# A change to a kernel

A Trainium2 kernel in raw Bass. Each change is traced through the code before it is run; then its result is given, and at the end why.

## The inputs

From the reference program:

~~~python
D_MODEL = 1024
BATCH = 1
SEQ = 1024
DEPTH = 2
PLE_DIM = 256
HEAD_DIM = 128
A_HEADS = D_MODEL // HEAD_DIM
A_WIDTH = A_HEADS * HEAD_DIM
B_HEADS = D_MODEL // HEAD_DIM
B_WIDTH = B_HEADS * HEAD_DIM
MIX_HEADS = A_HEADS + B_HEADS
EVEN_WIDTH = A_WIDTH + B_WIDTH
EVEN_IN = 3 * A_WIDTH + 3 * B_WIDTH + 2 * B_HEADS + EVEN_WIDTH
LRU_WIDTH = 2 * D_MODEL
LRU_BLOCKS = 16
LRU_BLOCK = LRU_WIDTH // LRU_BLOCKS
LRU_C = 8.0
CONV_WIDTH = 4
CHUNK = 64
N_EVEN = (DEPTH + 1) // 2
N_ODD = DEPTH // 2
EPS = 1e-6
kernel_name = "hybrid_hgrn2_gdn_rglru_trunk"
_drawn_inputs = setup_inputs
def setup_inputs(seed: int = 0) -> dict:
    key = jax.random.key(seed)
    ks = jax.random.split(key, 24)
    f32 = jnp.float32
    nrm = lambda k, shp: jax.random.normal(k, shp, f32)
    dt = jnp.exp(jax.random.uniform(ks[7], (N_EVEN, B_HEADS), f32,
                                    minval=float(np.log(1e-3)), maxval=float(np.log(1e-1))))
    a_base = jax.random.uniform(ks[18], (N_ODD, LRU_WIDTH), f32, minval=0.9, maxval=0.999)
    sig = a_base ** (1.0 / LRU_C)
    return {
        "x": nrm(ks[0], (BATCH, SEQ, D_MODEL)),
        "p": nrm(ks[1], (DEPTH, BATCH, SEQ, PLE_DIM)),
        "even_norm": 1.0 + 0.02 * nrm(ks[2], (N_EVEN, D_MODEL)),
        "even_w_in": nrm(ks[3], (N_EVEN, D_MODEL, EVEN_IN)) * D_MODEL ** -0.5,
        "hgrn_lb_logits": 0.5 * nrm(ks[4], (N_EVEN, A_WIDTH)),
        "gdn_conv_w": nrm(ks[5], (N_EVEN, CONV_WIDTH, 3 * B_WIDTH)) * CONV_WIDTH ** -0.5,
        "gdn_a_log": jnp.log(jax.random.uniform(ks[6], (N_EVEN, B_HEADS), f32, minval=1.0, maxval=16.0)),
        "gdn_dt_bias": dt + jnp.log(-jnp.expm1(-dt)),
        "even_head_norm": 1.0 + 0.02 * nrm(ks[8], (N_EVEN, EVEN_WIDTH)),
        "even_w_out": nrm(ks[9], (N_EVEN, EVEN_WIDTH, D_MODEL)) * EVEN_WIDTH ** -0.5,
        "odd_norm": 1.0 + 0.02 * nrm(ks[10], (N_ODD, D_MODEL)),
        "odd_w_in": nrm(ks[11], (N_ODD, D_MODEL, 2 * LRU_WIDTH)) * D_MODEL ** -0.5,
        "lru_conv_w": nrm(ks[12], (N_ODD, CONV_WIDTH, LRU_WIDTH)) * CONV_WIDTH ** -0.5,
        "lru_conv_b": 0.01 * nrm(ks[13], (N_ODD, LRU_WIDTH)),
        "lru_w_a": nrm(ks[14], (N_ODD, LRU_BLOCKS, LRU_BLOCK, LRU_BLOCK)) * LRU_BLOCK ** -0.5,
        "lru_b_a": 0.01 * nrm(ks[15], (N_ODD, LRU_WIDTH)),
        "lru_w_x": nrm(ks[16], (N_ODD, LRU_BLOCKS, LRU_BLOCK, LRU_BLOCK)) * LRU_BLOCK ** -0.5,
        "lru_b_x": 0.01 * nrm(ks[17], (N_ODD, LRU_WIDTH)),
        "lru_lambda": jnp.log(sig) - jnp.log1p(-sig),
        "odd_w_out": nrm(ks[19], (N_ODD, LRU_WIDTH, D_MODEL)) * LRU_WIDTH ** -0.5,
        "ple_norm": 1.0 + 0.02 * nrm(ks[20], (DEPTH, D_MODEL)),
        "ple_gate_w": nrm(ks[21], (DEPTH, D_MODEL, D_MODEL)) * D_MODEL ** -0.5,
        "ple_proj_w": nrm(ks[22], (DEPTH, PLE_DIM, D_MODEL)) * (0.5 * PLE_DIM ** -0.5),
        "final_norm": 1.0 + 0.02 * nrm(ks[23], (D_MODEL,)),
    }
def setup_inputs(seed=0):
    import zlib
    import numpy as np
    out = dict(_drawn_inputs(seed))
    spreads = {}
    factors = {'even_norm': 2.706,
     'even_head_norm': 5.336,
     'odd_norm': 6.074,
     'lru_b_a': 64.0,
     'lru_b_x': 45.023,
     'ple_norm': 64.0,
     'final_norm': 8.466,
     'lru_conv_b': 8.0}
    for name, (base, spread) in spreads.items():
        noise = np.random.default_rng([zlib.crc32(name.encode()), seed]).standard_normal(out[name].shape)
        drawn = base * np.exp(spread * noise) if base else spread * noise
        out[name] = jnp.asarray(drawn.astype(out[name].dtype))
    for name, factor in factors.items():
        out[name] = (out[name] * factor).astype(out[name].dtype)
    return out
~~~

## The kernel

This version passes the check below. Parts that the changes do not touch are left out, as marked.

~~~python
from contextlib import ExitStack
import concourse.bass as bass
from concourse import mybir
F32 = mybir.dt.float32
F32R = mybir.dt.float32r
U8 = mybir.dt.uint8
ACT = mybir.ActivationFunctionType
ALU = mybir.AluOpType
P = 128
HALF = 512
CHUNK = 128
LEVELS = 7
EPS = 1e-6
TAPS = 4
PAD = TAPS - 1
class Step:
    def __init__(self, sem, per_turn):
        self.sem, self.per_turn = sem, per_turn
    def at(self, turn, n):
        return turn * self.per_turn + n
def after(eng, step, turn, n):
    eng.wait_ge(step.sem, step.at(turn, n))
def spread(pieces, amounts):
    sums = [min(sum(amounts[:n + 1]), pieces) for n in range(len(amounts))]
    return sums[:-1] + [pieces]
def build_trunk(nc, x_in, p_in, even_norm, even_w_in, lb_logits, gdn_conv_w, gdn_a_log, gdn_dt_bias,
# ... lines 27 to 29 left out
    _, T, D = x_in.shape
    KD = D // P
    NC = T // CHUNK
    HC = NC // 2
    HEADS = D // P
    BLOCKS = lru_w_a.shape[1]
    KP = p_in.shape[3] // P
    AW = HEADS * P
    GATE0 = 6 * AW + 2 * HEADS
    assert T == 2 * HALF and KD == 8 and NC == 8 and HEADS == 8 and BLOCKS == 2 * HEADS and KP == 2
    with ExitStack() as ctx:
        def sb(name, shape, dt=F32):
            return ctx.enter_context(nc.sbuf_tensor(name, shape, dt))
        def sem(name):
            return ctx.enter_context(nc.semaphore(name))
        def step(name, per_turn):
            return Step(sem(name), per_turn)
# ... lines 47 to 55 left out
        zb = sb("zb", [P, 3, PAD + T + 1])
# ... lines 57 to 71 left out
        masks = sb("masks", [P, 2 * LEVELS + 1, P], U8)
        tiny = sb("tiny", [P, 4])
        dense = [ctx.enter_context(nc.psum_tensor(f"dense{i}", [P, HALF], F32)) for i in range(4)]
        work = [ctx.enter_context(nc.psum_tensor(f"work{i}", [P, HALF], F32)) for i in range(4)]
        def half(t, h):
            return t[:, h * HALF:(h + 1) * HALF]
        def chunk(t, c):
            return t[:, c * CHUNK:(c + 1) * CHUNK]
        def in_half(bank, c):
            return bank[:, (c % HC) * CHUNK:(c % HC + 1) * CHUNK]
        q_a, f_a, v_a, gate_a, k_a = (za[:, n, :] for n in range(5))
        q_b, k_b, v_b = (cv[:, n, :] for n in range(3))
        raw = [zb[:, n, PAD:PAD + T] for n in range(3)]
        tiles8 = [za[:, n, :] for n in range(5)] + [cv[:, n, :] for n in range(3)]
        C_CONV, C_HEAD, C_NORM, C_LB = 0, TAPS * 3 * HEADS, TAPS * 3 * HEADS + 2 * HEADS, P - HEADS
        C_ODD = P
        C_TAIL = 2 * P
        NORMS = [C_NORM, C_TAIL + 8, C_TAIL, C_TAIL + 16, C_TAIL + 24]
        def pairs(i):
            return head_cols[:, :, :].rearrange("p a c -> p (a c)")[:, i * BLOCKS:(i + 1) * BLOCKS]
        def squares(n, k):
            return raw[k % 2] if n in (2, 4) else (w1, w2)[k % 2][:, :]
        MADE = 6 + 6 * LEVELS + 2
        made = step("constants_made", 0)
        cleared = step("padding_cleared", 0)
        small_in = step("small_inputs_loaded", 0)
        vec_in = step("vectors_loaded", 0)
        vec_turned = step("vectors_turned", 0)
        vec_kept = step("vectors_kept", 0)
        vec_ready = step("vector_work_done", 0)
        x_loaded = step("x_loaded", 0)
        x_turned = step("x_turned", 0)
        x_kept = [step(f"x_half{h}_kept", 0) for h in range(2)]
        masks_ready = step("masks_ready", 0)
        split_begun = step("split_begun", 0)
        select_begun = step("select_begun", 0)
# ... lines 108 to 110 left out
        dense_ready = step("dense_ready", 0)
        taken = [step(f"dense_taken{n}", 0) for n in range(2)]
        norm_squared = step("norm_squared", KD)
        norm_summed = step("norm_summed", KD)
        norm_rooted = step("norm_rooted", 2)
# ... lines 116 to 139 left out
        o_scaled = [step("hgrn_output_scaled", 3), step("gdn_output_scaled", 3)]
        y_high = [step("hgrn_y_high", 1), step("gdn_y_high", 1)]
        y_ready = [step("hgrn_y_ready", 1), step("gdn_y_ready", 1)]
        b_cols = step("gdn_columns", 5)
        b_conv = step("gdn_convolved", 3 * TAPS)
        b_silu = step("gdn_silu", 4)
# ... lines 146 to 197 left out
        def proj(u, n):
            return [("P", u, i) for i in range(n)]
        def outp(u, kind="O"):
            return [(kind, u, n) for n in range(KD)]
        class DenseStep:
            def __init__(self, what, pair, tile, nth, rank):
                self.what, self.pair, self.tile, self.nth, self.rank = what, pair, tile, nth, rank
                self.pieces = 2 if what[0] in "OV" else 2 * KD
        class Plan:
            def __init__(self, pair, *windows):
                self.steps, self.tiles, self.final, self.uses, self.windows = [], [], [], [0, 0], []
                for window in windows:
                    pieces = []
                    for what in window:
                        s = self.add(what, pair)
                        pieces += [(s, k) for k in range(s.pieces)]
                        pair = 1 - pair
                    self.windows.append(pieces)
                self.pair = pair
            def add(self, what, pair):
                kind, _, n = what
                for _ in range(KP if kind == "J" and n == 0 else 1 if n == 0 or kind in "PG" else 0):
                    self.tiles.append(what)
                    self.final.append(0)
                s = DenseStep(what, pair, len(self.tiles) - 1, self.uses[pair], len(self.steps))
                self.uses[pair] += 1
                self.steps.append(s)
                for t in range(KP if kind == "J" else 1):
                    self.final[s.tile - t] = s.rank
                return s
        def before(*plans):
            found, off = [], 0
            for plan in reversed(plans):
                off += len(plan.steps)
                found += [f - off for f in reversed(plan.final)]
            return found[1], found[0]
        class Place:
            def __init__(self, plan, step0, tile0, use0, turn=0, looped=False, layer=None):
                self.plan, self.step0, self.tile0, self.use0, self.turn = plan, step0, tile0, use0, turn
                self.looped, self.layer = looped, layer
            def ready(self, rank):
                return self.turn * (len(self.plan.steps) if self.looped else 0) + (self.step0 + rank + 1)
            def taken(self, s):
                return self.turn * (self.plan.uses[s.pair] if self.looped else 0) + (self.use0[s.pair] + s.nth + 1)
            def split(self, tile):
                return self.turn * self.loop_tiles() + (self.tile0 + tile + 1)
            def loop_tiles(self):
                return len(self.plan.tiles) if self.looped else 0
            def slot(self, tile):
                return (self.tile0 + tile) % 2
            def end(self):
                p = self.plan
                return (self.step0 + len(p.steps), self.tile0 + len(p.tiles),
                        [self.use0[i] + p.uses[i] for i in range(2)])
        EVEN_N, ODD_N = 4, 2
        TURNS = BLOCKS // 2
        def turns_of(place, n, count, layer):
            def windows(first, last):
                ahead, m = [] if last else proj(0, n), n - n // 4
                now, late = proj(1, n), [] if first else outp(1, "V")
                return [now[:m] + late + now[m:], ahead[:m] + outp(0) + ahead[m:]]
# ... lines 259 to 264 left out
            def at(turn):
                if isinstance(turn, int) and turn == 0:
                    return Place(first, *start, layer=layer)
                if isinstance(turn, int):
                    k = turn
                    return Place(last, step0 + k * len(loop.steps), tile0 + k * len(loop.tiles),
                                 [use0[i] + k * loop.uses[i] for i in range(2)], layer=layer)
                return Place(loop, step0, tile0, use0, turn, looped=True, layer=layer)
            tail = Place(Plan(last.pair, outp(1)), *at(count - 1).end(), layer=layer)
            return at, tail, (first, loop, last)
        PRE_EVEN = Place(Plan(0, [("R", 0, 0)] + proj(0, EVEN_N)), 0, 0, [0, 0], layer="even")
        EVEN, EVEN_TAIL, EVEN_PLANS = turns_of(PRE_EVEN, EVEN_N, HEADS, "even")
        def behind(place, steps, layer=None):
            return Place(Plan(place.plan.pair, steps), *place.end(), layer=layer)
        PLE_STEPS = [("J", 0, n) for n in range(KD)] + [("G", 0, n) for n in range(KD)]
        PLE0 = behind(EVEN_TAIL, PLE_STEPS)
        PRE_ODD = behind(PLE0, proj(0, ODD_N), "odd")
        ODD, ODD_TAIL, ODD_PLANS = turns_of(PRE_ODD, ODD_N, TURNS, "odd")
        PLE1 = behind(ODD_TAIL, PLE_STEPS)
        def turns(eng, count, body):
            body(0)
            with eng.Fori(1, count - 1) as turn:
                body(turn)
            body(count - 1)
        FILLS_A = [24] + [4] * 8 + [4, 4, 4, 6, 6]
        FILLS_B = [6, 6, 24, 3, 3] + [1] * 13 + [1] * 15 + [3, 3, 4]
        FILLS_L = [16, 16, 4, 2, 2, 4, 4]
        class Filler:
            def __init__(self, place, window, weights, piece, done):
                self.pieces = place.plan.windows[window]
                self.upto = spread(len(self.pieces), weights)
                self.at = self.point = 0
                self.place, self.piece, self.done = place, piece, done
            def __call__(self):
                while self.at < self.upto[self.point]:
                    s, k = self.pieces[self.at]
                    if self.piece:
                        self.piece(s, k, self.place)
                    if self.done and k == s.pieces - 1:
                        self.done(s, self.place)
                    self.at += 1
                self.point += 1
            def finish(self):
                assert self.point == len(self.upto) and self.at == len(self.pieces)
        block = ctx.enter_context(nc.Block())
        @block.sync
        def _(sp):
            def load_rows(src, slot, at):
                n = src.shape[0]
                sp.dma_start(w1[at:at + n, slot * P:(slot + 1) * P], src).then_inc(vec_in.sem, 16)
# ... lines 315 to 323 left out
            load_rows(final_norm.rearrange("(m q) -> m q", q=P), 2, 24)
            sp.dma_start(tiny[0:HEADS, 1:2], gdn_a_log.rearrange("a (h b) -> (a h) b", b=1)).then_inc(small_in.sem, 16)
            sp.dma_start(tiny[0:HEADS, 2:3], gdn_dt_bias.rearrange("a (h b) -> (a h) b", b=1)).then_inc(small_in.sem, 16)
            def load(src, before, width=P):
                if before is not None:
                    sp.wait_ge(w_split.sem, before)
                dst = w_stage[:, :] if len(src.shape) == 2 else w_stage[:, :].rearrange("p (k n) -> p k n", n=P)
                sp.dma_start(dst, src).then_inc(w_in.sem, 16)
            def columns(w, at):
                return w[:, at].rearrange("(k p) n -> p k n", p=P)
# ... lines 334 to 341 left out
            def even_columns(u, n, head):
                return w_even[:, bass.ds(starts[u][n] + head * P, P)].rearrange("(k p) n -> p k n", p=P)
            def odd_columns(u, n, turn):
                at = n * BLOCKS * P + u * P
                return odd_w_in[0][:, bass.ds(at + turn * (2 * P), P)].rearrange("(k p) n -> p k n", p=P)
            for n in range(EVEN_N):
                load(even_columns(0, n, 0), 1 + n)
            def even_turn(turn):
                place = EVEN(turn)
                for t, (kind, u, n) in enumerate(place.plan.tiles):
                    if kind == "P":
                        load(even_columns(u, n, turn + 1 if u == 0 else turn), place.split(t - 1))
                    else:
                        load(even_w_out[0][bass.ds(turn * P + (AW - P if kind == "V" else 0), P), :],
                             place.split(t - 1))
            turns(sp, HEADS, even_turn)
            load(even_w_out[0][AW + (HEADS - 1) * P:AW + HEADS * P, :], EVEN_TAIL.split(-1))
            def load_ple(i, place):
                sp.dma_start(cv[:, 0:2, :].rearrange("p a b -> p (a b)").rearrange("p (c q) -> p c q", q=KP * P),
                             p_in[i, 0].rearrange("(c t) q -> t c q", t=P)).then_inc(p_loaded.sem, 16)
                for n in range(KP):
                    load(ple_proj_w[i][n * P:(n + 1) * P, :], place.split(n - 1))
                for n in range(KD):
                    load(ple_gate_w[i][:, n * P:(n + 1) * P].rearrange("(k p) n -> p k n", p=P), place.split(KP + n - 1))
            sp.wait_ge(y_ready[1].sem, HEADS)
            load_ple(0, PLE0)
            def load_gates(turn, u):
                sp.dma_start(w1[:, :].rearrange("p (a b) -> p a b", b=P)[:, 2 * u, :],
                             lru_w_a[0][bass.ds(turn * 2 + u, 1)].rearrange("g i j -> i (g j)")).then_inc(l_in[u].sem, 16)
                sp.dma_start(w1[:, :].rearrange("p (a b) -> p a b", b=P)[:, 2 * u + 1, :],
                             lru_w_x[0][bass.ds(turn * 2 + u, 1)].rearrange("g i j -> i (g j)")).then_inc(l_in[u].sem, 16)
# ... lines 373 to 396 left out
                sp.dma_start(out[0, c * P:(c + 1) * P, :], (w1, w2)[c % 2][:, :]).then_inc(stored[c % 2].sem, 16)
            for n in range(2):
                sp.wait_ge(stored[n].sem, 16 * NC // 2)
        @block.gpsimd
        def _(pool):
            build = zb[:, :, :].rearrange("p a b -> p (a b)")[:, 0:(2 * LEVELS + 1) * P].rearrange("p (a b) -> p a b", b=P)
            count = [0]
            def link(ins):
                count[0] += 1
                ins.then_inc(made.sem, 1)
                pool.wait_ge(made.sem, count[0])
            pool.memset(w_stage[:, :], 0.0).then_inc(cleared.sem, 1)
            link(pool.memset(ones[:, :], 1.0))
            link(pool.memset(ident[:, :], 0.0))
            link(pool.affine_select(out=ident[:, :], in_=ident[:, :], compare_op=ALU.not_equal, fill=1.0,
                                    base=0, pattern=[[-1, P]], channel_multiplier=1))
            link(pool.memset(upper[:, :], 1.0))
            link(pool.affine_select(out=upper[:, :], in_=upper[:, :], compare_op=ALU.is_ge, fill=0.0,
                                    base=0, pattern=[[1, P]], channel_multiplier=-1))
            link(pool.memset(build[:, :, :], 0.0))
            for l in range(LEVELS):
                b = 1 << l
                n = P // (2 * b)
                right = build[:, l, :].rearrange("p (n two b) -> p n two b", two=2, b=b)[:, :, 1, :]
                left = build[:, LEVELS + l, :].rearrange("p (n two b) -> p n two b", two=2, b=b)[:, :, 0, :]
                for v, off in ((right, 0), (left, b)):
                    link(pool.memset(v, 1.0))
                    link(pool.affine_select(out=v, in_=v, compare_op=ALU.is_ge, fill=0.0, base=-off,
                                            pattern=[[-2 * b, n], [0, b]], channel_multiplier=1))
                    link(pool.affine_select(out=v, in_=v, compare_op=ALU.is_ge, fill=0.0, base=off + b - 1,
                                            pattern=[[2 * b, n], [0, b]], channel_multiplier=-1))
            link(pool.tensor_copy(build[:, 2 * LEVELS, :], ident[:, :]))
            pool.memset(tiny[:, 0:1], EPS).then_inc(made.sem, 1)
            assert count[0] + 1 == MADE
            def split(slot, loaded, used):
                pool.wait_ge(w_in.sem, loaded)
                if used is not None:
                    pool.wait_ge(dense_ready.sem, used)
                pool.sem_inc(split_begun.sem, 1)
                pool.tensor_scalar(w_high[:, slot, :], w_stage[:, :], 1.0, 0.0, ALU.mult, ALU.add)\
                    .then_inc(w_split_high.sem, 1)
            def rest(slot, n):
                pool.wait_ge(w_split_high.sem, n)
                pool.tensor_tensor(w_low[:, slot, :], w_stage[:, :], w_high[:, slot, :].bitcast(F32),
                                   ALU.subtract).then_inc(w_split.sem, 1)
            def tile(place, t, used):
                slot = place.slot(t)
                split(slot, place.turn * (16 * place.loop_tiles()) + 16 * (place.tile0 + t + 2), used)
                rest(slot, place.split(t))
            def tiles(place, *plans):
                back, final = before(*plans), place.plan.final
                for t in range(len(final)):
                    tile(place, t, place.ready(final[t - 2] if t >= 2 else back[t]))
            tile(PRE_EVEN, 0, None)
            tile(PRE_EVEN, 1, None)
            for n in range(1, EVEN_N):
                tile(PRE_EVEN, 1 + n, n)
            def all_tiles(pre, count, at, plans, tail):
                first, loop, last = plans
                assert before(first) == before(loop)
                turns(pool, count, lambda turn: tiles(at(turn), pre if isinstance(turn, int) and turn == 0 else loop))
                tiles(tail, last)
# ... lines 459 to 464 left out
        def _(pe):
            def three(out_, wh, wl, xh_, xl_, first, last):
                pe.matmul(out_, wh, xh_, start=first, stop=False)
                pe.matmul(out_, wh, xl_, start=False, stop=False)
                return pe.matmul(out_, wl, xh_, start=False, stop=last)
            turn_now = [0]
            def free(s, place):
                if isinstance(place.turn, int) and place.taken(s) < 2:
                    return
                pe.wait_ge(taken[s.pair].sem, place.taken(s) - 1)
            def piece(s, n_piece, place):
                kind, u, n = s.what
# ... lines 477 to 496 left out
                    r.then_inc(dense_ready.sem, 1)
            def norm_sum(n, k):
                after(pe, norm_squared, n, k + 1)
                for h in range(2):
                    r = pe.matmul(work[h][:, :], ones[:, :], half(squares(n, k), h), start=k == 0, stop=k == KD - 1)
                r.then_inc(norm_summed.sem, 1)
            def turn_all(src, banks, st):
                for c in range(NC):
                    r = pe.transpose(in_half(banks[c // HC], c), chunk(src, c), ident[:, :])
                    if c % HC == HC - 1:
                        r.then_inc(st.sem, 1)
            pe.wait_ge(vec_in.sem, 16 * 12)
            pe.wait_ge(made.sem, MADE)
            for i, n in enumerate((P, P, 32)):
                r = pe.transpose(work[0][:, i * P:i * P + n], w1[0:n, i * P:(i + 1) * P], ident[0:n, 0:n])
            r.then_inc(vec_turned.sem, 1)
            pe.wait_ge(x_loaded.sem, 16 * NC)
            for k in range(KD + 2):
                if k < KD:
                    for h in range(2):
                        if k >= 2:
                            pe.wait_ge(x_kept[h].sem, k - 1)
                        for c in range(HC):
                            r = pe.transpose(in_half(dense[2 * (k % 2) + h], c),
                                             tiles8[h * HC + c][:, k * P:(k + 1) * P], ident[:, :])
# ... lines 522 to 524 left out
                if k >= 2:
                    norm_sum(0, k - 2)
            pre = PRE_EVEN.plan.steps
            pe.wait_ge(w_split.sem, 1)
            for h in range(2):
# ... lines 530 to 551 left out
            def head_sum(u, turn, sq):
                for h in range(2):
                    after(pe, o_kept[u], turn, 2 * h + 2)
                    pe.matmul(work[2 + h][:, :], ones[:, :], half(sq, h), start=True, stop=True)\
                        .then_inc(o_summed[u].sem, 1)
            def hgrn(turn, fill):
# ... lines 558 to 600 left out
                fill()
            def gdn(turn, fill):
                fill()
                for i in range(2):
# ... lines 605 to 660 left out
                for c in range(NC):
# ... lines 662 to 664 left out
                    else:
# ... lines 666 to 668 left out
                        after(pe, c_r, turn, c)
                    pe.matmul(work[1][:, 0:P], chunk(w3, c), chunk(v_b, c), start=True, stop=True).then_inc(c_v.sem, 1)
                    fill()
                    after(pe, c_vn, turn, c + 1)
# ... lines 673 to 686 left out
            def lru(u, turn, fill):
                fill()
                after(pe, l_in[u], turn, 32)
                after(pe, l_conv[u], turn, TAPS)
                blocks = w1[:, :].rearrange("p (a b) -> p a b", b=P)
                for i in range(2):
                    for h in range(2):
                        r = pe.matmul(work[2 * i + h][:, :], blocks[:, 2 * u + i, :], half(cv[:, 0, :], h),
                                      start=True, stop=True)
                    r.then_inc(l_gates[u].sem, 1)
                for _ in FILLS_L[1:]:
                    fill()
            def even_turn(turn):
                turn_now[0] = turn
                f = Filler(EVEN(turn), 0, FILLS_A, piece, None)
                hgrn(turn, f)
                f.finish()
                f = Filler(EVEN(turn), 1, FILLS_B, piece, None)
                gdn(turn, f)
                f.finish()
# ... lines 707 to 748 left out
            def odd_turn(turn):
                turn_now[0] = turn
                for u in range(2):
                    f = Filler(ODD(turn), u, FILLS_L, piece, None)
                    lru(u, turn, f)
                    f.finish()
# ... lines 755 to 768 left out
        def _(act):
            eps = tiny[:, 0:1]
            turn_now = [0]
            def evac(s, place):
# ... lines 773 to 788 left out
                act.activation(half(dst, 0), dense[2 * pair][:, :], ACT.Copy)\
                    .then_inc((lz_ready if odd else z_ready)[u].sem, 1)
                act.activation(half(dst, 1), dense[2 * pair + 1][:, :], ACT.Copy).then_inc(taken[pair].sem, 1)
            def norm_root(n):
                for h in range(2):
                    after(act, norm_summed, n, KD)
                    act.activation(half(w3, h), work[h][:, :], ACT.Sqrt, bias=eps, scale=1.0 / D)\
                        .then_inc(norm_rooted.sem, 1)
            def square(n, k):
                if k >= 2:
                    after(act, norm_summed, n, k - 1)
                act.activation(squares(n, k), x[:, k, :], ACT.Square).then_inc(norm_squared.sem, 1)
            def norm(n, split=True):
                norm_root(n)
                if split:
                    for k in range(KD):
                        after(act, norm_scaled, n, k + 1)
                        act.activation(xh[:, k, :], (w1, w2)[k % 2][:, :], ACT.Copy).then_inc(norm_high.sem, 1)
# ... lines 807 to 832 left out
            act.wait_ge(small_in.sem, 32)
            act.activation(tiny[0:HEADS, 3:4], tiny[0:HEADS, 1:2], ACT.Exp).then_inc(l_lam.sem, 1)
            act.wait_ge(dense_ready.sem, 1)
            dt = tiny[0:HEADS, 2:3]
# ... lines 837 to 839 left out
            for h in range(2):
                act.activation(w1[0:HEADS, h * HALF:(h + 1) * HALF], dense[h][0:HEADS, :], ACT.Abs, bias=dt)\
                    .then_inc(row_step.sem, 1)
                act.activation(w2[0:HEADS, h * HALF:(h + 1) * HALF], dense[h][0:HEADS, :], ACT.Relu, bias=dt)\
                    .then_inc(row_step.sem if h == 0 else taken[0].sem, 1)
            act.wait_ge(row_step.sem, 5)
            act.activation(w1[0:HEADS, :], w1[0:HEADS, :], ACT.Exp, scale=-1.0).then_inc(row_step.sem, 1)
# ... lines 847 to 854 left out
            def head_out(u, turn, o, sq):
                for h in range(2):
                    after(act, mixed[u], turn, h + 1)
                    bank = work[(0, 2)[u] + h]
                    act.activation(half(o, h), bank[:, :], ACT.Copy).then_inc(o_kept[u].sem, 1)
                    act.activation(half(sq, h), bank[:, :], ACT.Square).then_inc(o_kept[u].sem, 1)
                for h in range(2):
                    after(act, o_summed[u], turn, h + 1)
                    act.activation(half(sq, h), work[2 + h][:, :], ACT.Sqrt, bias=eps, scale=1.0 / P)\
                        .then_inc(o_rooted[u].sem, 1)
            def round_y(u, turn, o, st, high):
                after(act, st, turn, st.per_turn)
                act.activation(yh[:, u, :], o, ACT.Copy).then_inc(high.sem, 1)
            def hgrn(turn, fill):
# ... lines 869 to 871 left out
                act.activation(f_a, f_a, ACT.Sigmoid).then_inc(a_gates.sem, 1)
                act.activation(gate_a, gate_a, ACT.Silu).then_inc(a_gates.sem, 1)
                fill()
                fill()
# ... lines 876 to 878 left out
                            after(act, a_turned, turn, h + 1)
                            act.activation(half(v_a, h), work[h][:, :], ACT.Copy).then_inc(a_values.sem, 1)
                    fill()
                for h in range(2):
                    after(act, a_turned, turn, 2 + h + 1)
                    act.activation(half(k_a, h), work[h][:, :], ACT.Copy).then_inc(a_keys.sem, 1)
                fill()
                fill()
                fill()
                after(act, a_state, turn, HC)
                head_out(0, turn, q_a, f_a)
                fill()
                round_y(0, turn, q_a, o_scaled[0], y_high[0])
                fill()
            def gdn(turn, fill):
                for m in range(2):
                    after(act, b_conv, turn, TAPS * (m + 1))
                    act.activation(cv[:, m, :], cv[:, m, :], ACT.Silu).then_inc(b_silu.sem, 1)
                    after(act, b_silu, turn, m + 1)
                    act.activation(raw[m], cv[:, m, :], ACT.Square).then_inc(b_squared.sem, 1)
                for i in range(2):
                    for h in range(2):
                        after(act, b_summed, turn, 2 * i + h + 1)
                        act.activation(half(raw[i], h), work[2 * i + h][:, :], ACT.Sqrt, bias=eps)\
                            .then_inc(b_rooted.sem, 1)
                fill()
                fill()
                after(act, b_conv, turn, 3 * TAPS)
                act.activation(v_b, v_b, ACT.Silu).then_inc(b_silu.sem, 1)
                act.activation(zg[:, :], zg[:, :], ACT.Silu).then_inc(b_silu.sem, 1)
                after(act, b_normed, turn, 4)
                after(act, b_spread, turn, 1)
                for h in range(2):
                    act.activation(half(raw[0], h), work[h][:, :], ACT.Exp).then_inc(b_decay.sem, 1)
                act.activation(w1[:, :].rearrange("p (c t) -> p c t", t=P), wide(ident, NC), ACT.Copy)\
                    .then_inc(b_ident.sem, 1)
                act.activation(w3[:, :].rearrange("p (c t) -> p c t", t=P), wide(ident, NC), ACT.Copy)\
                    .then_inc(b_ident.sem, 1)
                fill()
                after(act, b_diff, turn, NC + 2)
                act.activation(raw[2], raw[2], ACT.Exp).then_inc(b_exp.sem, 1)
                act.activation(head_cols[:, 2, :], head_cols[:, 0, :], ACT.Exp).then_inc(b_exp.sem, 1)
                act.activation(head_cols[:, 3, :], head_cols[:, 3, :], ACT.Exp).then_inc(b_exp.sem, 1)
                fill()
                fill()
                for l in range(LEVELS):
                    if l:
                        for h in range(2):
                            after(act, b_u, turn, 2 * l + h + 1)
                            act.activation(half(w2, h), work[2 * h][:, :], ACT.Copy).then_inc(b_ukept.sem, 1)
                        fill()
                    fill()
                for c in range(NC):
                    if c:
                        fill()
                    after(act, c_v, turn, c + 1)
                    act.activation(chunk(w2, c), work[1][:, 0:P], ACT.Copy).then_inc(c_vn.sem, 1)
                    fill()
                head_out(1, turn, q_b, raw[0])
                fill()
                round_y(1, turn, q_b, o_scaled[1], y_high[1])
                fill()
                fill()
            def even_turn(turn):
                turn_now[0] = turn
                for w, (unit, weights) in enumerate(((hgrn, FILLS_A), (gdn, FILLS_B))):
                    f = Filler(EVEN(turn), w, weights, None, evac)
                    unit(turn, f)
                    f.finish()
            def wide(t, n):
                a = t[:, :]
                return bass.AP(a.tensor, a.offset, [list(a.ap[0]), [0, n], [1, P]])
            turns(act, HEADS, even_turn)
            def ple(i, tail, place, n_norm):
                for k in range(KD):
                    row = tail.plan.steps[k]
                    act.wait_ge(taken[row.pair].sem, tail.taken(row))
                    square(n_norm, k)
                    if k == 1:
# ... lines 958 to 960 left out
                def keep(n):
                    pair = place.plan.steps[n].pair
                    act.wait_ge(dense_ready.sem, place.ready(n))
                    act.activation(half(tiles8[n], 0), dense[2 * pair][:, :], ACT.Copy).then_inc(p_proj.sem, 1)
                    act.activation(half(tiles8[n], 1), dense[2 * pair + 1][:, :], ACT.Copy).then_inc(taken[pair].sem, 1)
                norm_root(n_norm)
                for k in range(KD):
# ... lines 968 to 970 left out
                for n in range(KD + 1):
                    if n < KD:
# ... lines 973 to 978 left out
                        act.activation(half(g, 0), dense[2 * pair][:, :], ACT.Sigmoid).then_inc(p_gate.sem, 1)
                        act.activation(half(g, 1), dense[2 * pair + 1][:, :], ACT.Sigmoid).then_inc(taken[pair].sem, 1)
                    if n:
                        after(act, p_added, i, n)
# ... lines 983 to 987 left out
            def lru(u, turn, fill):
# ... lines 989 to 1002 left out
                act.activation(za[:, 2, :], za[:, 2, :], ACT.Sqrt).then_inc(l_root[u].sem, 1)
                act.activation(za[:, u, :], za[:, u, :], ACT.Silu).then_inc(l_silu[u].sem, 1)
                for _ in range(4):
                    fill()
                round_y(u, turn, za[:, 3, :], l_vec[u], l_high[u])
                fill()
            def odd_turn(turn):
                for u in range(2):
                    f = Filler(ODD(turn), u, FILLS_L, None, evac)
                    lru(u, turn, f)
                    f.finish()
# ... lines 1014 to 1024 left out
        def _(dve):
            def evac(s, place):
                kind, u, n = s.what
                if kind not in "OV":
                    return
                pair = s.pair
                dve.wait_ge(dense_ready.sem, place.ready(s.rank))
                dve.tensor_tensor(half(x[:, n, :], 0), dense[2 * pair][:, :], half(x[:, n, :], 0), ALU.add)
                dve.tensor_tensor(half(x[:, n, :], 1), dense[2 * pair + 1][:, :], half(x[:, n, :], 1), ALU.add)\
                    .then_inc(taken[pair].sem, 1)
            def norm_start(n):
                for h in range(2):
                    after(dve, norm_rooted, n, h + 1)
                    dve.reciprocal(half(w3, h), half(w3, h)).then_inc(norm_inverse.sem, 1)
                after(dve, norm_inverse, n, 2)
            def norm(n):
                norm_start(n)
                def low(k):
                    after(dve, norm_high, n, k + 1)
                    dve.tensor_tensor(xl[:, k, :], (w1, w2)[k % 2][:, :], xh[:, k, :].bitcast(F32), ALU.subtract)\
                        .then_inc(norm_low.sem, 1)
                for k in range(KD):
                    if k >= 2:
                        after(dve, norm_low, n, k - 1)
                    dve.scalar_tensor_tensor(out=(w1, w2)[k % 2][:, :], in0=x[:, k, :],
                                             scalar=cols[:, NORMS[n] + k:NORMS[n] + k + 1], in1=w3[:, :],
                                             op0=ALU.mult, op1=ALU.mult).then_inc(norm_scaled.sem, 1)
                    if k:
                        low(k - 1)
                low(KD - 1)
            build = zb[:, :, :].rearrange("p a b -> p (a b)")[:, 0:(2 * LEVELS + 1) * P].rearrange("p (a b) -> p a b", b=P)
            dve.wait_ge(made.sem, MADE)
            dve.tensor_copy(masks[:, :, :], build).then_inc(masks_ready.sem, 1)
            dve.wait_ge(masks_ready.sem, 1)
            dve.memset(zb[:, :, 0:PAD], 0.0).then_inc(masks_ready.sem, 1)
            for k in range(KD):
                dve.wait_ge(x_turned.sem, 2 * k + 2)
                dve.tensor_copy(half(x[:, k, :], 1), dense[2 * (k % 2) + 1][:, :]).then_inc(x_kept[1].sem, 1)
            for h in range(2):
                dve.wait_ge(x_kept[h].sem, KD)
            norm(0)
            dve.wait_ge(vec_kept.sem, 1)
            lb = cols[:, C_LB:C_LB + HEADS]
            dve.tensor_tensor(lows[:, 0, :], lb, lb, ALU.subtract).then_inc(vec_ready.sem, 1)
            dve.wait_ge(l_lam.sem, 1)
            dve.reciprocal(lows[:, 2, :], lows[:, 1, :]).then_inc(vec_ready.sem, 1)
            dve.wait_ge(vec_ready.sem, 2)
            dve.tensor_tensor(lows[:, 0, :], lows[:, 1, :], lows[:, 2, :], ALU.mult).then_inc(vec_ready.sem, 1)
            dve.wait_ge(vec_ready.sem, 3)
            dve.tensor_tensor(lows[:, 2, :], lows[:, 0, :], lows[:, 0, :], ALU.subtract).then_inc(vec_ready.sem, 1)
            dve.wait_ge(vec_ready.sem, 4)
            dve.tensor_scalar(lows[:, 3, :], lows[:, 2, :], -1.0, 1.0, ALU.mult, ALU.add).then_inc(vec_ready.sem, 1)
            dve.wait_ge(l_lam.sem, 5)
# ... lines 1078 to 1082 left out
            dve.wait_ge(l_lam.sem, 6)
            dve.tensor_scalar(tiny[0:HEADS, 3:4], tiny[0:HEADS, 3:4], -1.0, None, ALU.mult).then_inc(vec_ready.sem, 1)
            dve.wait_ge(vec_ready.sem, 8)
            dve.memset(w3[0:HEADS, :], 1.0).then_inc(row_vec.sem, 1)
# ... lines 1087 to 1090 left out
            dve.wait_ge(row_vec.sem, 3)
            dve.tensor_scalar(w1[0:HEADS, :], w1[0:HEADS, :], tiny[0:HEADS, 3:4], None, ALU.mult).then_inc(row_vec.sem, 1)
            dve.wait_ge(row_vec.sem, 4)
            dve.tensor_tensor_scan(out=rows[0:HEADS, :], data0=w3[0:HEADS, :], data1=w1[0:HEADS, :], initial=0.0,
                                   op0=ALU.mult, op1=ALU.add).then_inc(row_vec.sem, 1)
            def select(out_, mask, data):
                dve.sem_inc(select_begun.sem, 1)
                return dve.copy_predicated(out_, mask, data)
            def over_chunks(n_mask, n, b=None):
                m = masks[:, n_mask, :]
                if b is not None:
                    m = m.rearrange("p (n two b) -> p n two b", two=2, b=b)[:, :, 1, :]
                dims = [list(d) for d in m.ap]
                return bass.AP(m.tensor, m.offset, [dims[0], [0, n]] + dims[1:])
            def by_blocks(t, b):
                return t.rearrange("p (n two b) -> p n two b", two=2, b=b)
            def repeat(v, b):
                dims = [list(d) for d in v.ap]
                return bass.AP(v.tensor, v.offset, dims[:-1] + [[0, b]])
            def head_out(u, turn, o, sq, gate, g_col, fill):
                after(dve, o_rooted[u], turn, 2)
                dve.reciprocal(sq, sq).then_inc(o_scaled[u].sem, 1)
                after(dve, o_scaled[u], turn, 1)
                dve.scalar_tensor_tensor(out=o, in0=o, scalar=g_col, in1=sq, op0=ALU.mult, op1=ALU.mult)\
                    .then_inc(o_scaled[u].sem, 1)
                after(dve, o_scaled[u], turn, 2)
                dve.tensor_tensor(o, o, gate, ALU.mult).then_inc(o_scaled[u].sem, 1)
                fill()
                after(dve, y_high[u], turn, 1)
                dve.tensor_tensor(yl[:, u, :], o, yh[:, u, :].bitcast(F32), ALU.subtract).then_inc(y_ready[u].sem, 1)
                fill()
            def convolve_start(turn):
                uc = unit_cols[:, 1, :]
                taps = cols[:, C_CONV:C_CONV + TAPS * 3 * HEADS].rearrange("p (f j) -> p f j", j=HEADS)
                dve.tensor_copy(uc[:, 0:3 * TAPS], taps[:, :, bass.ds(turn, 1)].rearrange("p f j -> p (f j)"))\
                    .then_inc(b_cols.sem, 1)
                dve.tensor_copy(uc[:, 12:13], cols[:, bass.ds(turn + C_HEAD + HEADS, 1)]).then_inc(b_cols.sem, 1)
                dve.tensor_copy(head_cols[:, 0:2, :],
                                gcols[:, :, :, bass.ds(turn, 1)].rearrange("p a c h -> p a (c h)")).then_inc(b_cols.sem, 1)
                after(dve, b_cols, turn, 3)
            def convolve(turn, m):
                uc = unit_cols[:, 1, :]
                s = next(s for s in EVEN(turn).plan.steps if s.what == ("P", 1, m))
                dve.wait_ge(taken[s.pair].sem, EVEN(turn).taken(s))
                for i in range(TAPS):
                    tap = TAPS - 1 - i
                    src = zb[:, m, tap:tap + T]
                    w = uc[:, 3 * tap + m:3 * tap + m + 1]
                    if i == 0:
                        dve.tensor_scalar(cv[:, m, :], src, w, None, ALU.mult).then_inc(b_conv.sem, 1)
                    else:
                        after(dve, b_conv, turn, TAPS * m + i)
                        dve.scalar_tensor_tensor(out=cv[:, m, :], in0=src, scalar=w, in1=cv[:, m, :],
                                                 op0=ALU.mult, op1=ALU.add).then_inc(b_conv.sem, 1)
            def hgrn(turn, fill):
                uc = unit_cols[:, 0, :]
# ... lines 1147 to 1156 left out
                after(dve, a_scores, turn, 1)
                dve.tensor_tensor(q_a, q_a, f_a, ALU.mult).then_inc(a_scaled.sem, 1)
                after(dve, a_scaled, turn, 1)
                for h in range(2):
# ... lines 1161 to 1198 left out
                head_out(0, turn, q_a, f_a, gate_a, unit_cols[:, 0, 2:3], fill)
            def gdn(turn, fill):
                uc = unit_cols[:, 1, :]
                for at in (0, 32):
# ... lines 1203 to 1257 left out
                def grow(t, n_mask, h, data):
                    return select(half(t, h).rearrange("p (c t) -> p c t", t=P), over_chunks(n_mask, HC),
                                  data.rearrange("p (c t) -> p c t", t=P)).then_inc(b_inv.sem, 1)
# ... lines 1261 to 1280 left out
                for c in range(NC):
                    if c:
                        after(dve, c_ks, turn, c)
                        dve.scalar_tensor_tensor(out=chunk(v_b, c), in0=work[0][:, 0:P], scalar=head_cols[:, 2, c:c + 1],
                                                 in1=chunk(v_b, c), op0=ALU.mult, op1=ALU.add).then_inc(c_r.sem, 1)
                        fill()
                    if c < NC - 1:
# ... lines 1288 to 1297 left out
            def even_turn(turn):
                for w, (unit, weights) in enumerate(((hgrn, FILLS_A), (gdn, FILLS_B))):
                    f = Filler(EVEN(turn), w, weights, None, evac)
                    unit(turn, f)
                    f.finish()
            turns(dve, HEADS, even_turn)
            Filler(EVEN_TAIL, 0, [1], None, evac)()
            def ple(i, place, n_norm):
# ... lines 1306 to 1311 left out
                for n in range(KD):
                    g, s = (w1, w2)[n % 2][:, :], place.plan.steps[KD + n]
                    dve.wait_ge(taken[s.pair].sem, place.taken(s))
                    dve.tensor_tensor(g, tiles8[n], g, ALU.mult).then_inc(p_prod.sem, 1)
                    after(dve, p_prod, i, n + 1)
# ... lines 1317 to 1365 left out
            def odd_turn(turn):
                for u in range(2):
                    f = Filler(ODD(turn), u, FILLS_L, None, evac)
                    lru(u, turn, f)
                    f.finish()
# ... lines 1371 to 1378 left out
_INS = ["x", "p", "even_norm", "even_w_in", "hgrn_lb_logits", "gdn_conv_w", "gdn_a_log", "gdn_dt_bias",
# ... lines 1380 to 1382 left out
def kernel(**inputs):
# ... lines 1384 to 1389 left out
    for name in _INS:
        a = _np.ascontiguousarray(inputs[name])
        arrays[f"in_{name}_dram"] = a
        args.append(nc.dram_tensor(f"in_{name}_dram", a.shape, _mybir.dt.from_np(a.dtype), kind="ExternalInput").ap())
    shape = inputs["x"].shape
    args.append(nc.dram_tensor("out_0_dram", shape, _mybir.dt.from_np(_np.dtype("float32")), kind="ExternalOutput").ap())
# ... lines 1396 to 1399 left out
~~~

## The check

Each version is built for the chip and then run in the instruction-level simulator with its race detector on. The run must end, and the outputs must be finite and agree with the reference within bounds. A version can fail by a data race, a semaphore race, a deadlock, NaN or inf, wrong values, a read of memory that it has not written, or a refusal by the build. The simulator fills memory that was never written with NaN and refuses most reads of bytes that still belong to an earlier tile.

## Change 1, to the kernel above

~~~diff
--- before.py
+++ after.py
@@ -91,6 +91,7 @@
             return head_cols[:, :, :].rearrange("p a c -> p (a c)")[:, i * BLOCKS:(i + 1) * BLOCKS]
         def squares(n, k):
             return raw[k % 2] if n in (2, 4) else (w1, w2)[k % 2][:, :]
+        IDENT_MADE = 4
         MADE = 6 + 6 * LEVELS + 2
         made = step("constants_made", 0)
         cleared = step("padding_cleared", 0)
@@ -287,11 +288,15 @@
                 body(turn)
             body(count - 1)
         FILLS_A = [24] + [4] * 8 + [4, 4, 4, 6, 6]
-        FILLS_B = [6, 6, 24, 3, 3] + [1] * 13 + [1] * 15 + [3, 3, 4]
-        FILLS_L = [16, 16, 4, 2, 2, 4, 4]
+        FILLS_B = [2, 6, 28, 3, 3] + [1] * 13 + [1] * 15 + [3, 3, 4]
+        FILLS_L = [16, 16, 4, 2, 10, 0, 0]
+        LAST_B = [0, 4, 2, 2, 2] + [1] * 13 + [0] * 18
+        LAST_L = [0, 16, 0, 0, 0, 0, 0]
         class Filler:
             def __init__(self, place, window, weights, piece, done):
                 self.pieces = place.plan.windows[window]
+                if len(self.pieces) == 2 * KD and len(weights) > 1:
+                    weights = {len(LAST_B): LAST_B, len(LAST_L): LAST_L}[len(weights)]
                 self.upto = spread(len(self.pieces), weights)
                 self.at = self.point = 0
                 self.place, self.piece, self.done = place, piece, done
@@ -406,6 +411,7 @@
                 ins.then_inc(made.sem, 1)
                 pool.wait_ge(made.sem, count[0])
             pool.memset(w_stage[:, :], 0.0).then_inc(cleared.sem, 1)
+            link(pool.memset(tiny[:, 0:1], EPS))
             link(pool.memset(ones[:, :], 1.0))
             link(pool.memset(ident[:, :], 0.0))
             link(pool.affine_select(out=ident[:, :], in_=ident[:, :], compare_op=ALU.not_equal, fill=1.0,
@@ -426,8 +432,7 @@
                     link(pool.affine_select(out=v, in_=v, compare_op=ALU.is_ge, fill=0.0, base=off + b - 1,
                                             pattern=[[2 * b, n], [0, b]], channel_multiplier=-1))
             link(pool.tensor_copy(build[:, 2 * LEVELS, :], ident[:, :]))
-            pool.memset(tiny[:, 0:1], EPS).then_inc(made.sem, 1)
-            assert count[0] + 1 == MADE
+            assert count[0] == MADE
             def split(slot, loaded, used):
                 pool.wait_ge(w_in.sem, loaded)
                 if used is not None:
@@ -506,7 +511,7 @@
                     if c % HC == HC - 1:
                         r.then_inc(st.sem, 1)
             pe.wait_ge(vec_in.sem, 16 * 12)
-            pe.wait_ge(made.sem, MADE)
+            pe.wait_ge(made.sem, IDENT_MADE)
             for i, n in enumerate((P, P, 32)):
                 r = pe.transpose(work[0][:, i * P:i * P + n], w1[0:n, i * P:(i + 1) * P], ident[0:n, 0:n])
             r.then_inc(vec_turned.sem, 1)
@@ -888,14 +893,16 @@
                 after(act, a_state, turn, HC)
                 head_out(0, turn, q_a, f_a)
                 fill()
-                round_y(0, turn, q_a, o_scaled[0], y_high[0])
-                fill()
-            def gdn(turn, fill):
                 for m in range(2):
                     after(act, b_conv, turn, TAPS * (m + 1))
                     act.activation(cv[:, m, :], cv[:, m, :], ACT.Silu).then_inc(b_silu.sem, 1)
                     after(act, b_silu, turn, m + 1)
                     act.activation(raw[m], cv[:, m, :], ACT.Square).then_inc(b_squared.sem, 1)
+                after(act, b_conv, turn, 3 * TAPS)
+                act.activation(v_b, v_b, ACT.Silu).then_inc(b_silu.sem, 1)
+                round_y(0, turn, q_a, o_scaled[0], y_high[0])
+                fill()
+            def gdn(turn, fill):
                 for i in range(2):
                     for h in range(2):
                         after(act, b_summed, turn, 2 * i + h + 1)
@@ -903,8 +910,8 @@
                             .then_inc(b_rooted.sem, 1)
                 fill()
                 fill()
-                after(act, b_conv, turn, 3 * TAPS)
-                act.activation(v_b, v_b, ACT.Silu).then_inc(b_silu.sem, 1)
+                s = next(s for s in EVEN(turn).plan.steps if s.what == ("P", 1, 3))
+                act.wait_ge(taken[s.pair].sem, EVEN(turn).taken(s))
                 act.activation(zg[:, :], zg[:, :], ACT.Silu).then_inc(b_silu.sem, 1)
                 after(act, b_normed, turn, 4)
                 after(act, b_spread, turn, 1)
@@ -1053,15 +1060,15 @@
                         low(k - 1)
                 low(KD - 1)
             build = zb[:, :, :].rearrange("p a b -> p (a b)")[:, 0:(2 * LEVELS + 1) * P].rearrange("p (a b) -> p a b", b=P)
-            dve.wait_ge(made.sem, MADE)
-            dve.tensor_copy(masks[:, :, :], build).then_inc(masks_ready.sem, 1)
-            dve.wait_ge(masks_ready.sem, 1)
-            dve.memset(zb[:, :, 0:PAD], 0.0).then_inc(masks_ready.sem, 1)
             for k in range(KD):
                 dve.wait_ge(x_turned.sem, 2 * k + 2)
                 dve.tensor_copy(half(x[:, k, :], 1), dense[2 * (k % 2) + 1][:, :]).then_inc(x_kept[1].sem, 1)
             for h in range(2):
                 dve.wait_ge(x_kept[h].sem, KD)
+            dve.wait_ge(made.sem, MADE)
+            dve.tensor_copy(masks[:, :, :], build).then_inc(masks_ready.sem, 1)
+            dve.wait_ge(masks_ready.sem, 1)
+            dve.memset(zb[:, :, 0:PAD], 0.0).then_inc(masks_ready.sem, 1)
             norm(0)
             dve.wait_ge(vec_kept.sem, 1)
             lb = cols[:, C_LB:C_LB + HEADS]
~~~

### Trace

1. The diff, hunk by hunk.
   - `IDENT_MADE = 4` is added.
   - `FILLS_B` and `FILLS_L` get new weights. `LAST_B` and `LAST_L` are chosen in `Filler` when a window has `2 * KD` = 16 pieces and more than one weight.
   - Pool: the EPS memset of `tiny[:, 0:1]` moves to the front, through `link`. The assert becomes `count[0] == MADE`.
   - PE: its wait on `made` drops from MADE to 4.
   - ACT: both Silu/Square pairs (`cv`, `raw[0]`, `raw[1]`) and the `v_b` Silu move from `gdn` into `hgrn`, ahead of `round_y(0, ...)`.
   - ACT: the `zg` Silu now waits on `taken` of step `("P", 1, 3)`.
   - DVE: the mask copy and `zb` padding memset move behind the `x` copies.

2. Counts on `made`. MADE = 6 + 42 + 2 = 50. Linked Pool instructions are now tiny 1, ones 2, ident memset 3, ident select 4, upper 5 and 6, build 7, 7 levels times 6 up to 49, and the copy 50. The assert holds. Value 4 means EPS, `ones` and `ident` are complete, because each `link` waits for its own count before the next instruction. The Trainium skill's GPSIMD page says consecutive Pool instructions are no barrier between cores; these waits supply one.

3. Does PE read anything later than count 4 without cover? The transposes read `ident` and `norm_sum` reads `ones`, both covered. `upper` finishes at 6. PE later executes `pe.wait_ge(w_split.sem, 1)`, and the first `w_split` increment follows Pool's wait for 50. The following attention work is covered. ACT reads `eps` in `norm_root(0)` after `norm_summed`, which PE raises after seeing `made` >= 4, so EPS is ordered too. `wide(ident, NC)` runs much later.

4. DVE's moved block. It keeps `made` >= 50 before reading `build`, and `masks_ready` >= 1 before the memset overwrites the start of the `zb` rows. Does something write `zb` in the interval? The x transposes read `tiles8`, which is `za` and `cv`, and norm 0 squares use `w1`, `w2`, since `squares` takes `raw` only for n in (2, 4). Projections into `zb` belong to `proj(1, ...)`, window 0 of turn 0, after `norm(0)`. Could DVE's later mask copy form a cycle? Its prior waits are `x_turned` and both `x_kept`. Of Pool and DVE, PE needs only count 4 and `x_kept[1]` there. ACT's startup lines 807 to 832 are left out; a wait on `masks_ready` ahead of its x copies would be fatal, but no printed line shows one.

5. Weight totals. Even window 0 has 64 pieces in the first turn, otherwise 64 + 16 = 80. Even window 1 has 48 + 16 + 16 = 80, or 16 in the last turn. New `FILLS_B`: 42 + 13 + 15 + 10 = 80, 36 points. `LAST_B`: 5 + 13 + 18 = 36 points. Odd windows hold 32 or 48, and 16 in the last window 1. New `FILLS_L` sums to 48 over 7 points, as does the length of `LAST_L`. The dictionary keys are 36 and 7. `FILLS_A` has 14 weights but its windows are 64 or 80, so no KeyError. `EVEN_TAIL` uses `[1]` on DVE and is exempt. ACT's fills remain 14 and 36: no `fill()` changed sides.

6. Middle even turns. Cumulative points were 6, 12, 36, 39, 42 and are now 2, 8, 36, 39, 42. Steps complete at 16 and 32, both within point 2 either way, so every `evac` keeps its place. PE piece 32 reuses the pair of P(0,0), whose evacuation lies in ACT's same point; the crossing is the old one.

7. Last even turn, `outp(0)`: 8 steps of 2 pieces. Cumulative 0, 4, 6, 8, 10, then 11 to 16, then level. Step 2 (pieces 4, 5) at point 2 needs step 0 taken, which DVE does at point 1. Step 5 starts at point 5 and needs step 3, evacuated at point 3. PE always needs an earlier DVE point, so no cycle arises from the weights. `sums` is capped at 16 and reaches it, so `finish` holds.

8. Odd units. In the middle turns P steps still finish at points 0 and 1. Out steps use 4, 2, 10 pieces at points 2, 3, 4. At point 4, steps 3 to 7 run; step 5 waits for step 3, taken by DVE in its own point 4. After the gate matmuls PE's `lru` contains only fills, so DVE's unit work needs nothing beyond PE's point 1 but pieces. Both walk the same list and alternate. In the last window all 16 pieces lie at point 1, behind PE's gate matmuls. ACT can therefore obtain `l_gates` before PE's own point 1. ACT's `evac` for kind O appears to be DVE's work, since DVE's increments `taken` for "OV". DVE's own `lru` body is left out.

9. ACT's moved work in `hgrn`. Is `("P", 1, 2)` evacuated when ACT waits for `b_conv` 12? ACT has passed 13 fills, cumulative 74, and this step ends at piece 48 in both the first and middle turns. Its `taken` lets DVE convolve.

10. Does DVE convolve before it needs `y_high[0]`? ACT now gives `y_high[0]` only after `b_conv` 12. DVE's `head_out(0, ...)` is the last line of its `hgrn` and waits for `y_high[0]`. A `convolve` inside DVE's `gdn` would deadlock. The calls are in left-out lines. Printed evidence: `convolve_start` waits for `b_cols` 3 directly after its own three increments, although the step has 5 per turn, so it comes before the other two; DVE's `gdn` opens with `for at in (0, 32)`, a two-trip loop, rather than with `convolve_start`. The plan also places three P(1,·) steps ahead of the V steps. This fits convolution within `hgrn`; nothing printed contradicts it.

11. Buffer hazards of the early work. The Square into `raw[m]` overwrites what `convolve(turn, m)` reads, but waits for `b_conv` 4(m+1), its fourth tap. The padding columns are outside `raw`. The `v_b` Silu waits for `b_conv` 12. `head_out(0)` uses `q_a`, `f_a` and banks `work[0..3]`, none of which is `cv` or `zb`. The `b_silu` order stays q, k, v, zg, that is 1 to 4, so a wait on 3 keeps its meaning.

12. The `zg` Silu. ACT evacuates P(1,3) by the last `hgrn` fill (piece 80, or 64 in turn 0), with `taken` raised by the second half. The new wait names exactly that count and was issued for an earlier instruction, so it cannot hang. The first half precedes it on ACT, which the skill's PSUM page describes as strict FIFO. `taken` has two incrementers, but PE reuses a pair only after the previous count, so increments on one pair are serial. The lost `b_conv` wait covered `v_b`, which now carries it.

13. Weighing. Counts, fill lengths and pair rotation close. The riskiest new access is the Square into `raw[m]` during `hgrn`, closed by `after(act, b_conv, turn, TAPS * (m + 1))`. The residual risk is a deadlock through DVE's unseen call order or an unseen ACT wait on `masks_ready`. The forecast is a pass.

Verdict before the run: it passes the check (chance of passing: 84 in 100).

### Result

The version passed the check.

## Why change 1 passed

A near version failed with a data race:

~~~text
RaceCondition: Single-core race (core 0)
READ(tiny) without proper synchronization with prior op WRITE(tiny) which is Pool instruction #56, but this READ is only synchronized with Pool instructions through #9.
Prior Instruction I-487 :  PL Memset wait:S[constants_made]>=49 out=[dt.float32@tiny_set:[[4, 128], [1, 1]]] mode=Const constant=897988541  update:S[constants_made]++1
Current Instruction I-6624 : ACT Activation wait:S[norm_summed]>=8 out=[dt.float32@w3_set:[[1024, 128], [1, 512]]] in=[dt.float32@work0_set:[[512, 128], [1, 512]], dt.float32@tiny_set:[[4, 128], [1, 1]], 0.0009765625, 0] func=ActivationFunctionType.Sqrt  update:S[norm_rooted]++1
~~~

From that version to this one (the hunks that bear on the fault; 2 others are left out):

~~~diff
--- before.py
+++ after.py
@@ -92,4 +92,5 @@
         def squares(n, k):
             return raw[k % 2] if n in (2, 4) else (w1, w2)[k % 2][:, :]
+        IDENT_MADE = 4
         MADE = 6 + 6 * LEVELS + 2
         made = step("constants_made", 0)
@@ -407,4 +412,5 @@
                 pool.wait_ge(made.sem, count[0])
             pool.memset(w_stage[:, :], 0.0).then_inc(cleared.sem, 1)
+            link(pool.memset(tiny[:, 0:1], EPS))
             link(pool.memset(ones[:, :], 1.0))
             link(pool.memset(ident[:, :], 0.0))
@@ -427,6 +433,5 @@
                                             pattern=[[2 * b, n], [0, b]], channel_multiplier=-1))
             link(pool.tensor_copy(build[:, 2 * LEVELS, :], ident[:, :]))
-            pool.memset(tiny[:, 0:1], EPS).then_inc(made.sem, 1)
-            assert count[0] + 1 == MADE
+            assert count[0] == MADE
             def split(slot, loaded, used):
                 pool.wait_ge(w_in.sem, loaded)
@@ -507,5 +512,5 @@
                         r.then_inc(st.sem, 1)
             pe.wait_ge(vec_in.sem, 16 * 12)
-            pe.wait_ge(made.sem, 3)
+            pe.wait_ge(made.sem, IDENT_MADE)
             for i, n in enumerate((P, P, 32)):
                 r = pe.transpose(work[0][:, i * P:i * P + n], w1[0:n, i * P:(i + 1) * P], ident[0:n, 0:n])
~~~

The easiest place to break was the early release of PE. PE now waits only for `IDENT_MADE`, and `norm_sum` raises `norm_summed`. That is the semaphore on which ACT's `norm_root` reads `bias=eps` from `tiny[:, 0:1]`. The read of EPS can be covered by its own wait, or by an EPS write that lies inside the prefix that PE waits for; the change does the second.

`link(pool.memset(tiny[:, 0:1], EPS))` does this. It is the first linked instruction, so count 1 is EPS, 2 is `ones`, and 3 and 4 are `ident`. `pe.wait_ge(made.sem, IDENT_MADE)` with 4 orders ACT's read through PE.

The near version kept `pool.memset(tiny[:, 0:1], EPS).then_inc(made.sem, 1)` last, as count 50, and had `pe.wait_ge(made.sem, 3)`. Its message names that pair: Pool Memset I-487, issued after `constants_made` >= 49, and ACT Sqrt I-6624, waiting on `norm_summed` >= 8. The read was ordered only through Pool #9, while the write is Pool #56. In the kernel before the change, PE's wait for `MADE` = 50 protected the read.

The deciding rule is in the message: a read must be synchronized with the prior write. The Trainium skill's architecture overview agrees that engines synchronize only through semaphores.

Two other hunks between the near version and this one are left out, and the message names neither.

On a chip. No chip run of this version is shown, and a pass in the simulator leaves that open.

The trace in hindsight. The forecast was right. Step 3, with the counts of step 2, decided it: EPS is count 1, PE waits for 4, and ACT reads `eps` only after `norm_summed`. Step 12 closed the `zg` read with the added `taken` wait, although the body of `evac` is partly left out. Step 13 ranked the Square into `raw[m]` as riskiest, but the near run shows the `eps` read was the place that broke. Step 10 inferred DVE's call order from left-out lines, and step 4 left a possible ACT wait on `masks_ready` open. The passing run settles both for the simulator: neither deadlocks.

To carry over. When a wait on a setup counter is lowered, list every buffer whose readers were ordered through that wait, including readers on a third engine reached through another semaphore, and check that each write lies at or below the new count or that its reader is covered by another wait.
